# A change to a kernel

A Trainium2 kernel in raw Bass. Each change is traced through the code before it is run; then its result is given, and at the end why.

## The inputs

From the reference program:

~~~python
D_MODEL = 1024
BATCH = 1
SEQ = 512
DEPTH = 1
HEAD_DIM = 64
N_HEADS_SB = 8
N_HEADS_FOX = 8
D_SB = N_HEADS_SB * HEAD_DIM
D_FOX = N_HEADS_FOX * HEAD_DIM
D_FF = 2816
CONV_WIDTH = 3
Q_BLOCK = 128
LN_EPS = 1e-5
DEEPNORM_ALPHA = (2.0 * DEPTH) ** 0.25
DEEPNORM_BETA = (8.0 * DEPTH) ** -0.25
FORGET_BIAS_MEAN = 3.0
SPLIT_SIZES = (D_SB, D_SB, D_SB, D_FOX, D_FOX, D_FOX, N_HEADS_FOX, D_MODEL, D_MODEL)
SPLIT_POINTS = tuple(int(v) for v in np.cumsum(SPLIT_SIZES)[:-1])
N_IN = int(sum(SPLIT_SIZES))
kernel_name = 'hybrid_stickbreak_fox_convglu_deepnorm'
_drawn_inputs = setup_inputs
def setup_inputs(seed: int = 0) -> dict:
    key = jax.random.key(seed)
    ks = jax.random.split(key, 16)
    f32 = jnp.float32
    x = jax.random.normal(ks[0], (BATCH, SEQ, D_MODEL), f32)
    col_scale = np.ones((N_IN,), np.float32)
    bounds = (0,) + SPLIT_POINTS + (N_IN,)
    for idx in (2, 5):
        col_scale[bounds[idx]:bounds[idx + 1]] = DEEPNORM_BETA
    bias_offset = np.zeros((N_IN,), np.float32)
    bias_offset[bounds[6]:bounds[7]] = FORGET_BIAS_MEAN
    w_in = jax.random.normal(ks[1], (DEPTH, D_MODEL, N_IN), f32) * D_MODEL ** -0.5 * jnp.asarray(col_scale)
    b_in = 0.02 * jax.random.normal(ks[2], (DEPTH, N_IN), f32) + jnp.asarray(bias_offset)
    w_proj_sb = jax.random.normal(ks[3], (DEPTH, D_SB, D_MODEL), f32) * D_SB ** -0.5 * DEEPNORM_BETA
    w_proj_fox = jax.random.normal(ks[4], (DEPTH, D_FOX, D_MODEL), f32) * D_FOX ** -0.5 * DEEPNORM_BETA
    w_out = jax.random.normal(ks[5], (DEPTH, D_MODEL, D_MODEL), f32) * D_MODEL ** -0.5 * DEEPNORM_BETA
    ln1_g = 1.0 + 0.02 * jax.random.normal(ks[6], (DEPTH, D_MODEL), f32)
    ln1_b = 0.02 * jax.random.normal(ks[7], (DEPTH, D_MODEL), f32)
    w_up = jax.random.normal(ks[8], (DEPTH, D_MODEL, 2 * D_FF), f32) * D_MODEL ** -0.5
    w_conv = jax.random.normal(ks[9], (DEPTH, CONV_WIDTH, D_FF), f32) * CONV_WIDTH ** -0.5
    b_conv = 0.02 * jax.random.normal(ks[10], (DEPTH, D_FF), f32)
    w_down = jax.random.normal(ks[11], (DEPTH, D_FF, D_MODEL), f32) * D_FF ** -0.5 * DEEPNORM_BETA
    ln2_g = 1.0 + 0.02 * jax.random.normal(ks[12], (DEPTH, D_MODEL), f32)
    ln2_b = 0.02 * jax.random.normal(ks[13], (DEPTH, D_MODEL), f32)
    return {'x': x, 'w_in': w_in, 'b_in': b_in, 'w_proj_sb': w_proj_sb,
            'w_proj_fox': w_proj_fox, 'w_out': w_out, 'ln1_g': ln1_g, 'ln1_b': ln1_b,
            'w_up': w_up, 'w_conv': w_conv, 'b_conv': b_conv, 'w_down': w_down,
            'ln2_g': ln2_g, 'ln2_b': ln2_b}
def setup_inputs(seed=0):
    import zlib
    import numpy as np
    out = dict(_drawn_inputs(seed))
    spreads = {}
    factors = {'ln1_b': 2.741, 'b_conv': 8.0, 'ln2_g': 2.892, 'ln2_b': 2.747}
    for name, (base, spread) in spreads.items():
        noise = np.random.default_rng([zlib.crc32(name.encode()), seed]).standard_normal(out[name].shape)
        drawn = base * np.exp(spread * noise) if base else spread * noise
        out[name] = __import__('jax').numpy.asarray(drawn.astype(out[name].dtype))
    for name, factor in factors.items():
        out[name] = (out[name] * factor).astype(out[name].dtype)
    return out
~~~

## The kernel

This version passes the check below. Parts that the changes do not touch are left out, as marked.

~~~python
import concourse.bass as bass
from concourse import mybir
from contextlib import ExitStack
P = 128
D_MODEL = 1024
SEQ = 512
HEAD_DIM = 64
D_SB = 512
D_FOX = 512
N_FORGET = 8
D_FF = 2816
CONV_WIDTH = 3
LN_EPS = 1e-5
ALPHA = 2.0 ** 0.25
KB = D_MODEL // P
SB = SEQ // P
FB = D_FF // P
PAIRS = D_SB // P
HALVES = 2 * PAIRS
NG = 2 * KB
BIG = 1e30
# ... lines 22 to 29 stand in the diff
W_SLOTS = 4
RESIDENT = 5
COL_QK = 0
COL_G = COL_QK + 4 * PAIRS
COL_F = COL_G + NG
COL_CW = COL_F + 1
COL_CB = COL_CW + CONV_WIDTH * FB
# ... lines 37 to 49 stand in the diff
    ds = bass.ds
    K = 1024
    area_w = (nc.sbuf_base + 63) // 64 * 64
    area_x, area_o, area_g = area_w + 32 * K, area_w + 64 * K, area_w + 96 * K
    area_a, area_c = area_w + 128 * K, area_w + 198 * K
    assert area_c + 5952 + 4 * K <= nc.sbuf_usable_end
    def at(name, shape, dt, offset):
        return nc.alloc_sbuf_tensor_at(name, shape, dt, offset=offset)
# ... lines 58 to 69 left out
    oT_hi = at("oT_hi", [P, KB, SEQ], f32r, area_o)
    oT_lo = at("oT_lo", [P, KB, SEQ], f32r, area_o + 16 * K)
# ... lines 72 to 82 left out
    g_all = at("g_all", [P, NG, SEQ], f32, area_g)
# ... lines 84 to 86 left out
    qk_hi = at("qk_hi", [P, 3, SEQ], f32r, area_a + 16 * K)
    qk_lo = at("qk_lo", [P, 3, SEQ], f32r, area_a + 22 * K)
    q_bias_rows = at("q_bias_rows", [P, 2, SEQ], f32r, area_a + 66 * K)
    k_bias_rows = at("k_bias_rows", [P, 2, SEQ], f32r, area_a + 28 * K)
# ... lines 91 to 108 stand in the diff
    mg_t = at("mg_t", [P, 2, SEQ], f32, area_a + 64 * K)
    aT = at("aT", [P, FB, SEQ], f32, area_a)
    conv = at("conv", [P, 2, SEQ], f32, area_a + 44 * K)
    gelu = at("gelu", [P, 2, SEQ], f32, area_a + 48 * K)
    q_stack = at("q_stack", [P, SEQ], f32r, area_c + 5952)
    k_stack = at("k_stack", [P, SEQ], f32r, area_c + 5952 + 2 * K)
# ... lines 115 to 122 stand in the diff
    q_bias = at("q_bias", [P, 4 * PAIRS], f32, small)
    fx_nmax = at("fx_nmax", [P, SB], f32, small + 64)
# ... lines 125 to 137 left out
    with ExitStack() as ctx:
        ps = ctx.enter_context(nc.psum_tensor("ps", [P, 8 * 512], f32))
        def bank(i):
            return ps[:, 512 * i:512 * (i + 1)]
        SB_PS, FX_PS = 0, 3 * 512
        def sem(name):
            return ctx.enter_context(nc.semaphore(name))
# ... lines 145 to 156 left out
        block_done = sem("block_done")
# ... lines 158 to 160 left out
        v_ready = sem("v_ready")
        f_absed, f_exped, f_lned = sem("f_absed"), sem("f_exped"), sem("f_lned")
        f_mined, f_logged, f_cumed = sem("f_mined"), sem("f_logged"), sem("f_cumed")
        f_split, f_lo_done, f_part, f_ready = sem("f_split"), sem("f_lo_done"), sem("f_part"), sem("f_ready")
        block_read = sem("block_read")
# ... lines 166 to 177 stand in the diff
                                                      sem("fx_normed"))
        fx_w_hi, fx_w_split = sem("fx_w_hi"), sem("fx_w_split")
        o_low_done, o_added = [sem("sb_o_low"), sem("fx_o_low")], [sem("sb_o_added"), sem("fx_o_added")]
        o_hi_done, o_split = [sem("sb_o_hi"), sem("fx_o_hi")], [sem("sb_o_split"), sem("fx_o_split")]
        stack_in = sem("stack_in")
# ... lines 183 to 189 left out
        x1_turned, x1_hi_done, x1_split = sem("x1_turned"), sem("x1_hi_done"), sem("x1_split")
        cv_biased, cv_one, cv_done, gelu_done = sem("cv_biased"), sem("cv_one"), sem("cv_done"), sem("gelu_done")
# ... lines 192 to 198 stand in the diff
        def rows_of(e):
            return slice(HEAD_DIM * e, HEAD_DIM * (e + 1))
# ... lines 201 to 207 left out
        def _(sp):
            def load(n, slot):
                sp.dma_start(w_raw[:, slot, :], w_stream[ds(n, 1), :, :].rearrange("o p c -> p (o c)")
                             if not isinstance(n, int) else w_stream[n, :, :]).then_inc(raw_in[slot], 16)
# ... lines 212 to 227 left out
            def load_when_free(n):
                sp.wait_ge(block_done, n - (W_SLOTS - 1))
                load(n, n % W_SLOTS)
            def stack(e, b):
                src = slice(HEAD_DIM * e, HEAD_DIM * (e + 1))
                k_hi, k_lo = ((qk_hi, 1), (qk_lo, 1)) if b == 0 else ((k_bias_rows, e), (qk_lo, 2))
                for dst, (part, j), low in ((q_stack, (qk_hi, 2 * b), 0), (q_stack, (qk_hi, 2 * b), 1),
                                            (k_stack, k_hi, 0), (k_stack, k_lo, 1)):
                    rows_ = slice(HEAD_DIM * low, HEAD_DIM * (low + 1))
                    sp.dma_start(plain(dst[rows_, :]), plain(part[src, j, :])).then_inc(stack_in, 16)
            for n in range(W_SLOTS, N_PAIR + 3):
                load_when_free(n)
# ... lines 240 to 273 stand in the diff
            for s in range(SB):
                load_when_free(N_UP + s)
                sp.wait_ge(merged, FREE_MERGE + 2 * s + 2)
                sp.dma_start(x1[:, s, :], x_tok[P * s:P * (s + 1), :]).then_inc(tok_in[s], 16)
# ... lines 278 to 305 left out
        def _(pool):
            def low(n, slot):
                pool.wait_ge(hi_ready, n + 1)
                nc.gpsimd.tensor_tensor(w_lo[:, slot, :], w_raw[:, slot, :], plain(w_hi[:, slot, :]),
                                        ALU.subtract).then_inc(lo_ready, 1)
            def v_low(pair):
                for b in range(2):
                    pool.wait_ge(v_hi_done, pair * 2 + (b + 1))
                    nc.gpsimd.tensor_tensor(v_parts[:, b, :, :, 1, :], v_of_pair(pair, b),
                                            plain(v_parts[:, b, :, :, 0, :]), ALU.subtract).then_inc(v_split, 1)
            assert (N_PAIR + 3) % 4 == 0
            with pool.Fori(0, (N_PAIR + 3) // 4) as i:
# ... lines 318 to 330 stand in the diff
                    low(4 * i + (N_MERGE + 1 + j), (N_MERGE + 1 + j) % 4)
                    pool.wait_ge(wout_hi_done, d + 1)
                    row_block = (slice(None), ds(d, 1))
                    nc.gpsimd.tensor_tensor(wout_lo[row_block].rearrange("p o c -> p (o c)"),
                                            wout_raw[row_block].rearrange("p o c -> p (o c)"),
                                            plain(wout_hi[row_block].rearrange("p o c -> p (o c)")),
                                            ALU.subtract).then_inc(wout_split, 1)
# ... lines 338 to 348 left out
        def _(act):
# ... lines 350 to 355 left out
            def high(n, slot, turn, used):
                arrived(n, slot, turn)
                if used is not None:
                    act.wait_ge(block_done, used)
                nc.scalar.activation(w_hi[:, slot, :], w_raw[:, slot, :], ACT.Copy).then_inc(hi_ready, 1)
            def high_in_order(n):
                high(n, n % 4, n // 4, n - 3 if n >= 4 else None)
# ... lines 363 to 383 left out
            def read_qk(pair, j, bank_, done, free):
                act.wait_ge(block_done, done)
                if free is not None:
                    act.wait_ge(qk_split, free)
                bias = (q_bias if j % 2 == 0 else col)[:, ds(pair * 4 + j, 1)]
                nc.scalar.activation(qk_t[:, j % 2, :], bank(bank_), ACT.Identity, bias=bias,
                                     scale=HEAD_DIM ** -0.5 if j % 2 == 0 else 1.0).then_inc(block_read, 1)
            act.wait_ge(const_ready, 1)
# ... lines 392 to 467 stand in the diff
                    nc.scalar.activation(gate, gate, ACT.Sigmoid).then_inc(gated, 1)
                high_in_order(N_MERGE + d + 3)
                act.wait_ge(wout_in[d], 16)
                nc.scalar.activation(wout_hi[:, d, :], wout_raw[:, d, :], ACT.Copy).then_inc(wout_hi_done, 1)
            def root(k):
                act.wait_ge(ln_aggred, k + 1)
                nc.scalar.activation(ln_log[:], bn_mv[:, 1:2], ACT.Ln, bias=ln_eps[:]).then_inc(ln_logged, 1)
# ... lines 475 to 533 left out
        def _(dve):
            def split_lo(out_lo, whole, part_hi):
                return nc.vector.tensor_tensor(out_lo, whole, plain(part_hi), ALU.subtract)
            for k in range(KB):
                dve.wait_ge(xhi_ready, k + 1)
                split_lo(xT_lo[:, k, :], xT_raw[:, k, :], xT_hi[:, k, :]).then_inc(xlo_ready, 1)
# ... lines 540 to 550 stand in the diff
            for i, b in enumerate(V_READ):
                s, br = b // 2, b % 2
                if i < 2 * SB - 1:
                    dve.wait_ge(v_summed, i + 1)
                else:
                    dve.wait_ge(block_done, KB)
                nc.vector.tensor_tensor(v_all[:, s, 512 * br:512 * (br + 1)], bank(b),
                                        vb_row[:, 512 * br:512 * (br + 1)], ALU.add).then_inc(v_ready, 1)
# ... lines 559 to 584 left out
            def select_bias(h, e):
                other = other_rows(e)
                nc.vector.tensor_scalar(q_bias_rows[other, e, :], f_lhs[other, :], col[other, ds(COL_MASK + h, 1)],
                                        None, ALU.mult).then_inc(sel_ready, 1)
            def split_qk(j, m, read):
# ... lines 590 to 599 left out
                if j < 2:
                    lo = split_lo(qk_lo[:, j, :], whole, qk_hi[:, j, :])
                elif j == 2:
                    for r, e in halves:
                        lo = split_lo(q_bias_rows[r, e, :], qk_t[r, 0, :], qk_hi[r, 2, :])
                else:
                    for r, e in halves:
                        lo = split_lo(qk_lo[r, 2, :], qk_t[r, 1, :], k_bias_rows[r, e, :])
                lo.then_inc(qk_split, 1)
# ... lines 609 to 704 stand in the diff
                    dve.wait_ge(block_done, d + (N_MERGE + 1))
                    dve.wait_ge(gated, d * 2 + 2)
# ... lines 707 to 804 left out
        def _(pe):
            def product(out_, lhs, rhs, start=False, stop=False):
                return nc.tensor.matmul(out_, lhs, rhs, start=start, stop=stop, skip_group_check=True)
# ... lines 808 to 813 left out
            def column_block(n, slot, bank_, ks=range(KB)):
                weight_ready(n)
                for k in ks:
                    w = (slice(None), slot, slice(P * k, P * (k + 1)))
                    last = split_product(bank(bank_), w_hi[w], w_lo[w], xT_hi[:, k, :], xT_lo[:, k, :],
                                         k == 0, k == KB - 1)
                if KB - 1 in ks:
                    last.then_inc(block_done, 1)
# ... lines 822 to 848 left out
            for j in range(4):
                if j < 2:
                    pe.wait_ge(v_ready, 2 + j)
                else:
                    pe.wait_ge(block_read, j - 1)
                column_block(N_QK0 + j, (N_QK0 + j) % 4, 6 + j % 2)
            def masked(base, places, branch):
                for o, n_blocks in places:
# ... lines 857 to 966 stand in the diff
                    last.then_inc(block_done, 1)
            def turn(s):
                for half_ in range(2):
                    pe.wait_ge(ln_done, 2 * s + half_ + 1)
                    for k in range(4):
                        c = P * (4 * half_ + k)
                        last = nc.tensor.transpose(bank(2 * s + half_)[:, P * k:P * (k + 1)], x1[:, s, c:c + P],
# ... lines 974 to 1041 left out
            for s in range(SB):
                for half_ in range(2):
                    for f in range(FB - RESIDENT, FB):
# ... lines 1045 to 1047 left out
                        last = down(s, half_, f, a_slot(f), r_hi, r_lo, f - (FB - RESIDENT))
                    last.then_inc(out_done, 1)
V_READ = (0, 6, 7, 1, 2, 3, 4, 5)
# ... lines 1051 to 1062 stand in the diff
    from concourse.bass_utils import run_bass_kernel_spmd
    x2, w_in, b_in = np.asarray(x)[0], np.asarray(w_in)[0], np.asarray(b_in)[0]
    w_out, w_up, w_down = np.asarray(w_out)[0], np.asarray(w_up)[0], np.asarray(w_down)[0]
# ... lines 1066 to 1071 left out
    v_cols = np.concatenate([w_in[:, v_sb:v_sb + D_SB], w_in[:, v_fx:v_fx + D_FOX]], axis=1)
    stream = [v_cols[P * k:P * (k + 1)] for k in range(KB)]
    stream.append(columns(w_in[:, f0:f0 + N_FORGET][:, head_of], 0))
# ... lines 1075 to 1083 stand in the diff
        stream += [columns(w_up, P * f), columns(w_up, D_FF + P * f)]
    stream += [w_down[P * f:P * (f + 1)] for f in range(FB)]
    assert len(stream) == N_BLOCKS
# ... lines 1087 to 1096 left out
    vectors += [b_conv[P * f:P * (f + 1)] for f in range(FB)]
    cols = np.concatenate([np.stack(vectors, axis=1), sel], axis=1)
# ... lines 1099 to 1105 stand in the diff
    arrays = {name: np.ascontiguousarray(value) for name, value in arrays.items()}
    nc = bacc.Bacc("TRN2", target_bir_lowering=False, num_devices=1)
    args = [nc.dram_tensor(name, value.shape, mybir.dt.from_np(value.dtype), kind="ExternalInput").ap()
# ... lines 1109 to 1113 left out
~~~

## The check

Each version is built for the chip and then run in the instruction-level simulator with its race detector on. The run must end, and the outputs must be finite and agree with the reference within bounds. A version can fail by a data race, a semaphore race, a deadlock, NaN or inf, wrong values, a read of memory that it has not written, or a refusal by the build. The simulator fills memory that was never written with NaN and refuses most reads of bytes that still belong to an earlier tile.

## Change 1, to the kernel above

~~~diff
--- before.py
+++ after.py
@@ -22,8 +22,21 @@
 N_F = KB
 N_QK0 = N_F + 1
 N_PAIR = N_QK0 + 4
-N_LAST = N_PAIR + 8 * (PAIRS - 1)
-N_MERGE = N_LAST + 4
+def fills_of_halves():
+    fills, gate = [], 0
+    for h in range(HALVES):
+        if h % 2 == 1 and h < HALVES - 1:
+            fills.append([("qk", j) for j in range(4)])
+        else:
+            n = 4 if h == HALVES - 2 else 3
+            fills.append([("gate", gate + i) for i in range(n)])
+            gate += n
+    assert gate == NG
+    return fills
+FILLS = fills_of_halves()
+FIRST = [N_PAIR + sum(map(len, FILLS[:h])) for h in range(HALVES + 1)]
+SHARES = {4: (5, 12, 8, 7), 3: (5, 9, 5, 5)}
+N_MERGE = FIRST[HALVES]
 N_UP = N_MERGE + KB
 N_DOWN = N_UP + 2 * FB
 N_BLOCKS = N_DOWN + FB
@@ -37,13 +50,10 @@
 COL_SEL = COL_CB + FB
 COL_MASK = COL_SEL + 6
 N_COLS = COL_MASK + N_FORGET
-SB_OFF = [0, 640, 1024, 512]
-FX_OFF = [896, 1024, 512, 0]
+KEY_OFF = [0, 640, 1024, 512]
+QUERY_OFF = [896, 1024, 512, 0]
 FLAT = 1280
-SB_MASKED = [(0, 1), (512, 2), (1024, 1)]
-FX_MASKED = [(384, 1), (768, 2), (1152, 1)]
-LATER_OFF = [0, 3 * P]
-LATER = 5 * P
+MASKED = [(384, 1), (768, 2), (1152, 1)]
 def layer(nc, xT, x_tok, w_stream, w_out, cols, rows, square, out):
     f32, f32r, bf16 = mybir.dt.float32, mybir.dt.float32r, mybir.dt.bfloat16
     ACT, ALU, AX = mybir.ActivationFunctionType, mybir.AluOpType, mybir.AxisListType
@@ -91,18 +101,16 @@
     qk_t = at("qk_t", [P, 2, SEQ], f32, area_a + 32 * K)
     v_parts = at("v_parts", [P, 2, SB, 2, 2, HEAD_DIM], f32r, area_a + 36 * K)
     sb_t = at("sb_t", [P, FLAT], f32, area_a + 44 * K)
-    sb_lo = at("sb_lo", [P, FLAT], f32r, area_a + 44 * K)
-    sb_hi = at("sb_hi", [P, FLAT], f32r, area_a + 49 * K)
-    o_low = [at("sb_o_low", [P, SEQ], f32, area_a + 44 * K), at("fx_o_low", [P, SEQ], f32, area_a + 54 * K)]
-    o_sum = [at("sb_o_sum", [P, SEQ], f32, area_a + 46 * K), at("fx_o_sum", [P, SEQ], f32, area_a + 56 * K)]
+    sb_r = at("sb_r", [P, FLAT], f32, area_a + 49 * K)
+    sb_hi = at("sb_hi", [P, FLAT], f32r, area_a + 44 * K)
+    sb_lo = at("sb_lo", [P, FLAT], f32r, area_a + 49 * K)
+    o_low = [at("sb_o_low", [P, SEQ], f32, area_a + 64 * K), at("fx_o_low", [P, SEQ], f32, area_a + 54 * K)]
+    o_sum = [at("sb_o_sum", [P, SEQ], f32, area_a + 64 * K), at("fx_o_sum", [P, SEQ], f32, area_a + 56 * K)]
     fx_p = at("fx_p", [P, FLAT], f32, area_a + 54 * K)
     fx_hi = at("fx_hi", [P, FLAT], f32r, area_a + 54 * K)
     fx_lo = at("fx_lo", [P, FLAT], f32r, area_a + 59 * K)
-    later = at("later", [P, LATER], f32, area_a + 59 * K)
-    later_lo = at("later_lo", [P, LATER], f32r, area_a + 59 * K)
-    later_hi = at("later_hi", [P, LATER], f32r, area_a + 59 * K + 4 * LATER)
     vb_row = at("vb_row", [P, 1024], f32, area_a + 44 * K)
-    sq_raw = at("sq_raw", [P, 5, P], f32, area_a + 54 * K)
+    sq_raw = at("sq_raw", [P, 3, P], f32, area_a + 54 * K)
     wout_hi = at("wout_hi", [P, KB, D_MODEL], f32r, area_a)
     wout_raw = at("wout_raw", [P, KB, D_MODEL], f32, area_a + 32 * K)
     wout_lo = at("wout_lo", [P, KB, D_MODEL], f32r, area_a + 32 * K)
@@ -115,8 +123,6 @@
     f_lhs = at("f_lhs", [P, SEQ], f32, area_c)
     col = at("col", [P, N_COLS], f32, area_c + 2048)
     ident = at("ident", [P, P], f32, area_c + 2048 + 576)
-    neg_tri = at("neg_tri", [P, P], f32r, area_c + 2624 + 512)
-    neg_one = at("neg_one", [P, P], f32r, area_c + 2624 + 1024)
     ident_bf = at("ident_bf", [P, P], bf16, area_c + 2624 + 1536)
     mask_bf = at("mask_bf", [P, 2, 2, P], bf16, area_c + 2624 + 1792)
     small = area_c + 2624 + 2816
@@ -166,12 +172,9 @@
         qk_hi_done, qk_split = sem("qk_hi_done"), sem("qk_split")
         v_hi_done, v_split = sem("v_hi_done"), sem("v_split")
         sel_ready = sem("sel_ready")
-        sb_scored, sb_summed, sb_mixed = sem("sb_scored"), sem("sb_summed"), sem("sb_mixed")
-        sb_absed, sb_exped, sb_lned, sb_weighed = (sem("sb_absed"), sem("sb_exped"), sem("sb_lned"),
-                                                   sem("sb_weighed"))
-        sb_soft, sb_soft_hi, sb_soft_split = sem("sb_soft"), sem("sb_soft_hi"), sem("sb_soft_split")
-        later_part, later_summed = sem("later_part"), sem("later_summed")
-        later_hi_done, later_split = sem("later_hi_done"), sem("later_split")
+        sb_scored, sb_turned, sb_mixed = sem("sb_scored"), sem("sb_turned"), sem("sb_mixed")
+        sb_absed, sb_relued, sb_exped, sb_lned = sem("sb_absed"), sem("sb_relued"), sem("sb_exped"), sem("sb_lned")
+        sb_summed, sb_logged, sb_weighed = sem("sb_summed"), sem("sb_logged"), sem("sb_weighed")
         sb_w_hi, sb_w_split = sem("sb_w_hi"), sem("sb_w_split")
         fx_scored, fx_turned, fx_mixed = sem("fx_scored"), sem("fx_turned"), sem("fx_mixed")
         fx_maxed, fx_exped, fx_inverted, fx_normed = (sem("fx_maxed"), sem("fx_exped"), sem("fx_inverted"),
@@ -192,7 +195,6 @@
         act_ready, a_hi_done, a_split = sem("act_ready"), sem("a_hi_done"), sem("a_split")
         STACK = 4 * 16
         N_RESIDENT = N_BLOCKS - RESIDENT
-        FREE = 1
         FREE_MERGE = 4
         FREE_ACT = 2
         block = ctx.enter_context(nc.Block())
@@ -240,34 +242,24 @@
                 if n == N_PAIR + 1:
                     sp.wait_ge(qk_split, 2)
                     stack(0, 0)
-            def half(pair, e, turn, first):
-                h = pair * 2 + e
-                for k in range(4):
-                    m = first + 3 + k
-                    sp.wait_ge(block_done, turn + (m - 3))
-                    load(turn + m, m % 4)
+            for h in range(HALVES):
+                pair, e = h // 2, h % 2
+                for k in range(len(FILLS[h])):
+                    load_when_free(FIRST[h] + 3 + k)
                     if k == 0:
                         sp.wait_ge(sb_scored, h + 1)
                         sp.wait_ge(qk_split, pair * 4 + 4)
                         stack(e, 1)
-                sp.wait_ge(fx_scored, h + FREE + 1)
-                if e == 1:
-                    sp.wait_ge(qk_split, (pair + 1) * 4 + 2)
-                stack(1 - e, 0)
-            with sp.Fori(0, PAIRS - 1) as pair:
-                for e in range(2):
-                    half(pair, e, pair * 8, N_PAIR + 4 * e)
-            load_when_free(N_LAST + 3)
-            sp.wait_ge(sb_scored, HALVES - 1)
-            stack(1, 0)
-            for n in range(N_LAST + 4, N_LAST + 7):
-                load_when_free(n)
-            load_when_free(N_MERGE + 3)
-            sp.wait_ge(fx_mixed, HALVES + FREE)
+                if h < HALVES - 1:
+                    sp.wait_ge(fx_scored, h + 1)
+                    sp.wait_ge(qk_split, (h + 1) // 2 * 4 + 2)
+                    stack(1 - e, 0)
+            assert FIRST[HALVES] == N_MERGE
+            sp.wait_ge(fx_mixed, HALVES)
             for k in range(KB):
                 if k == 3:
-                    sp.wait_ge(o_split[0], HALVES + FREE)
-                    sp.wait_ge(o_split[1], HALVES + FREE)
+                    sp.wait_ge(o_split[0], HALVES)
+                    sp.wait_ge(o_split[1], HALVES)
                 sp.dma_start(wout_raw[:, k, :], w_out[P * k:P * (k + 1), :]).then_inc(wout_in[k], 16)
                 if k % 2 == 1:
                     load_when_free(N_MERGE + 4 + k // 2)
@@ -318,13 +310,12 @@
                 for j in range(4):
                     low(4 * i + j, j)
             pool.wait_ge(v_ready, 2 * SB)
-            with pool.Fori(0, PAIRS - 1) as pair:
-                v_low(pair)
-                for j in range(8):
-                    low(pair * 8 + (N_PAIR + 3 + j), j % 4)
-            v_low(PAIRS - 1)
-            for n in range(N_LAST + 3, N_MERGE + 1):
-                low(n, n % 4)
+            for h in range(HALVES):
+                if h % 2 == 0:
+                    v_low(h // 2)
+                for n in range(FIRST[h] + 3, FIRST[h + 1] + 3):
+                    if n <= N_MERGE:
+                        low(n, n % 4)
             with pool.Fori(0, 2) as i:
                 for j in range(4):
                     d = 4 * i + j
@@ -392,76 +383,70 @@
             for j in range(4):
                 high_in_order(N_QK0 + j + 3)
                 read_qk(0, j, 6 + j % 2, N_QK0 + j + 1, j - 1 if j >= 2 else None)
-            def read_block(pair, place, blocks, n):
-                kind, index, bank_ = blocks[place]
+            def read_fill(h, k):
+                kind, index = FILLS[h][k]
                 if kind == "gate":
-                    act.wait_ge(block_done, n + 1)
-                    nc.scalar.activation(g_all[:, ds(index, 1), :].rearrange("p o c -> p (o c)"), bank(bank_),
-                                         ACT.Identity, bias=col[:, ds(COL_G + index, 1)]).then_inc(block_read, 1)
+                    act.wait_ge(block_done, FIRST[h] + k + 1)
+                    nc.scalar.activation(g_all[:, index, :], bank(fill_bank(h, k)), ACT.Identity,
+                                         bias=col[:, COL_G + index:COL_G + index + 1]).then_inc(block_read, 1)
                 else:
-                    read_qk(pair + 1, index, bank_, n + 1, (pair + 1) * 4 + (index - 1))
-            def half(pair, e, blocks, n0, highs):
-                h = pair * 2 + e
-                at_place = {pl: n0 + k for k, pl in enumerate(sorted(blocks))}
-                act.wait_ge(o_split[0], h + FREE)
+                    pair = h // 2 + 1
+                    read_qk(pair, index, fill_bank(h, k), FIRST[h] + k + 1, pair * 4 + (index - 1))
+            def fill(h, k):
+                if k < len(FILLS[h]):
+                    if FIRST[h] + k + 3 < N_MERGE + 3:
+                        high_in_order(FIRST[h] + k + 3)
+                    read_fill(h, k)
+            def half(h):
+                pair, e = h // 2, h % 2
+                scores = ps[:, SB_PS:SB_PS + FLAT]
+                if h > 0:
+                    act.wait_ge(sb_w_split, h)
+                    act.wait_ge(sb_mixed, h)
                 act.wait_ge(sb_scored, h + 1)
-                nc.scalar.activation(sb_t[:], ps[:, SB_PS:SB_PS + FLAT], ACT.Abs).then_inc(sb_absed, 1)
+                nc.scalar.activation(sb_t[:], scores, ACT.Abs).then_inc(sb_absed, 1)
+                nc.scalar.activation(sb_r[:], scores, ACT.Relu).then_inc(sb_relued, 1)
                 act.wait_ge(sb_absed, h + 1)
                 nc.scalar.activation(sb_t[:], sb_t[:], ACT.Exp, scale=-1.0).then_inc(sb_exped, 1)
                 act.wait_ge(sb_exped, h + 1)
                 nc.scalar.activation(sb_t[:], sb_t[:], ACT.Ln, bias=1.0).then_inc(sb_lned, 1)
                 if e == 0:
-                    act.wait_ge(sb_mixed, h + FREE)
-                    act.wait_ge(fx_mixed, h + FREE)
+                    if h > 0:
+                        act.wait_ge(fx_mixed, h)
                     for b in range(2):
                         nc.scalar.activation(v_parts[:, b, :, :, 0, :], v_of_pair(pair, b),
                                              ACT.Copy).then_inc(v_hi_done, 1)
-                if 0 in blocks:
-                    highs(0)
-                    read_block(pair, 0, blocks, at_place[0])
-                act.wait_ge(o_split[1], h + FREE)
+                fill(h, 0)
+                act.wait_ge(sb_logged, h + 1)
+                nc.scalar.activation(sb_t[:], sb_t[:], ACT.Exp).then_inc(sb_weighed, 1)
+                if h > 0:
+                    act.wait_ge(o_split[1], h)
                 act.wait_ge(fx_maxed, h * SB + SB)
                 for r in range(SB):
-                    off, width = FX_OFF[r], P * (r + 1)
+                    off, width = QUERY_OFF[r], P * (r + 1)
                     nc.scalar.activation(fx_p[:, off:off + width], ps[:, FX_PS + off:FX_PS + off + width], ACT.Exp,
                                          bias=fx_nmax[:, r:r + 1],
                                          accum_out=fx_sum[:, r:r + 1]).then_inc(fx_exped, 1)
-                if 1 in blocks:
-                    highs(1)
-                    read_block(pair, 1, blocks, at_place[1])
-                act.wait_ge(sb_summed, h + 1)
-                nc.scalar.activation(sb_t[:], ps[:, SB_PS:SB_PS + FLAT], ACT.Exp).then_inc(sb_weighed, 1)
-                if 2 in blocks:
-                    highs(2)
-                    read_block(pair, 2, blocks, at_place[2])
+                fill(h, 1)
+                act.wait_ge(sb_turned, h + 1)
+                nc.scalar.activation(sb_hi[:], scores, ACT.Copy).then_inc(sb_w_hi, 1)
+                fill(h, 2)
                 act.wait_ge(fx_turned, h + 1)
                 nc.scalar.activation(fx_hi[:], ps[:, FX_PS:FX_PS + FLAT], ACT.Copy).then_inc(fx_w_hi, 1)
-                if 3 in blocks:
-                    highs(3)
-                    read_block(pair, 3, blocks, at_place[3])
+                fill(h, 3)
                 for b, mixed in ((0, sb_mixed), (1, fx_mixed)):
-                    act.wait_ge(mixed, h + FREE + 1)
+                    act.wait_ge(mixed, h + 1)
+                    if b == 0 and h > 0:
+                        act.wait_ge(o_split[0], h)
                     nc.scalar.activation(o_low[b][HEAD_DIM * e:HEAD_DIM * (e + 1), :],
                                          ps[HEAD_DIM:P, 512 * (6 + b):512 * (7 + b)], ACT.Copy
                                          ).then_inc(o_low_done[b], 1)
             act.wait_ge(v_ready, 2 * SB)
-            act.sem_inc(sb_weighed, FREE)
-            act.sem_inc(fx_exped, FREE * SB)
-            with act.Fori(0, PAIRS - 1) as pair:
-                for e in range(2):
-                    n0 = pair * 8 + (N_PAIR + 4 * e)
-                    def highs(place, n0=n0, e=e):
-                        m = N_PAIR + 4 * e + place + 3
-                        high(None, m % 4, pair * 2 + m // 4, pair * 8 + (m - 3))
-                    half(pair, e, loop_blocks(pair)[e], n0, highs)
-            for e in range(2):
-                def highs(place, e=e):
-                    n = N_LAST + 2 * e + (place // 2) + 3
-                    high_in_order(n)
-                half(PAIRS - 1, e, LAST_BLOCKS[e], N_LAST + 2 * e, highs)
+            for h in range(HALVES):
+                half(h)
             table(SET_SIGMOID)
-            act.wait_ge(sb_mixed, HALVES + FREE)
-            act.wait_ge(fx_mixed, HALVES + FREE)
+            act.wait_ge(sb_mixed, HALVES)
+            act.wait_ge(fx_mixed, HALVES)
             for d in range(KB):
                 for b in range(2):
                     gate = g_all[:, d + KB * b, :]
@@ -540,11 +525,9 @@
             dve.wait_ge(const_in, 48)
             nc.vector.tensor_scalar(q_bias[:], col[:, COL_QK:COL_QK + 4 * PAIRS], HEAD_DIM ** -0.5, None,
                                     ALU.mult)
-            nc.vector.tensor_copy(neg_tri[:], sq_raw[:, 1, :])
-            nc.vector.tensor_copy(neg_one[:], sq_raw[:, 2, :])
             nc.vector.tensor_copy(ident_bf[:], sq_raw[:, 0, :])
             for side in range(2):
-                nc.vector.tensor_copy(mask_bf[:, :, side, :], sq_raw[:, 3:5, :])
+                nc.vector.tensor_copy(mask_bf[:, :, side, :], sq_raw[:, 1:3, :])
             nc.vector.memset(ln_eps[:], LN_EPS)
             nc.vector.memset(f_zero[:], 0.0).then_inc(const_ready, 1)
             dve.wait_ge(vb_in, 16)
@@ -609,96 +592,65 @@
             select_bias(0, 0)
             for j in range(4):
                 split_qk(j, j, j + 1)
-            def split_next(pair, j):
+            def split_next(h, j):
+                if h % 2 == 0 or FILLS[h][0][0] != "qk":
+                    return
+                pair = h // 2 + 1
                 if j < 2:
-                    dve.wait_ge(sb_scored, pair * 2 + 2)
+                    dve.wait_ge(sb_scored, h + 1)
                 else:
-                    dve.wait_ge(fx_scored, pair * 2 + (2 + FREE))
-                split_qk(j, pair * 4 + (4 + j), pair * 8 + (4 + 4 + j + 1))
-            def fx_max(h):
-                dve.wait_ge(fx_scored, h + FREE + 1)
-                dve.wait_ge(fx_exped, h * SB + FREE * SB)
+                    dve.wait_ge(fx_scored, h + 1)
+                split_qk(j, pair * 4 + j, FIRST[h] - N_QK0 + j + 1)
+            def half(h):
+                pair, e = h // 2, h % 2
+                dve.wait_ge(sb_relued, h + 1)
+                dve.wait_ge(sb_lned, h + 1)
                 for r in range(SB):
-                    off, width = FX_OFF[r], P * (r + 1)
+                    keys = slice(QUERY_OFF[r], QUERY_OFF[r] + P * (r + 1))
+                    nc.vector.tensor_tensor_scan(sb_t[:, keys][:, ::-1], sb_t[:, keys][:, ::-1], sb_r[:, keys][:, ::-1],
+                                                 0.0, ALU.add, ALU.add).then_inc(sb_summed, 1)
+                dve.wait_ge(sb_summed, (h + 1) * SB)
+                nc.vector.tensor_tensor(sb_t[:], ps[:, SB_PS:SB_PS + FLAT], sb_t[:],
+                                        ALU.subtract).then_inc(sb_logged, 1)
+                dve.wait_ge(fx_scored, h + 1)
+                if h > 0:
+                    dve.wait_ge(fx_exped, h * SB)
+                for r in range(SB):
+                    off, width = QUERY_OFF[r], P * (r + 1)
                     nc.vector.tensor_reduce(fx_nmax[:, r:r + 1], ps[:, FX_PS + off:FX_PS + off + width], AX.X,
                                             ALU.max, negate=True).then_inc(fx_maxed, 1)
-            def half(pair, e, qk):
-                h = pair * 2 + e
-                last = isinstance(pair, int)
-                if last:
-                    fx_max(h)
-                    if e == 0:
-                        select_bias(h + 1, 1)
-                dve.wait_ge(sb_lned, h + 1)
-                nc.vector.scalar_tensor_tensor(sb_t[:], ps[:, SB_PS:SB_PS + FLAT], 0.0, sb_t[:], ALU.max,
-                                               ALU.add).then_inc(sb_soft, 1)
-                dve.wait_ge(sb_soft, h + 1)
-                nc.vector.tensor_copy(sb_hi[:], sb_t[:]).then_inc(sb_soft_hi, 1)
-                nc.vector.tensor_tensor(later[:, LATER_OFF[1] + P:LATER_OFF[1] + 2 * P],
-                                        sb_t[:, SB_OFF[2] + P:SB_OFF[2] + 2 * P], sb_t[:, SB_OFF[3]:SB_OFF[3] + P],
-                                        ALU.add).then_inc(later_part, 1)
-                nc.vector.tensor_copy(later[:, LATER_OFF[1]:LATER_OFF[1] + P],
-                                      sb_t[:, SB_OFF[2]:SB_OFF[2] + P]).then_inc(later_part, 1)
-                nc.vector.tensor_copy(later[:, 0:P], sb_t[:, SB_OFF[1]:SB_OFF[1] + P]).then_inc(later_part, 1)
-                dve.wait_ge(later_part, h * 3 + 3)
-                nc.vector.tensor_tensor(later[:, P:3 * P], sb_t[:, SB_OFF[1] + P:SB_OFF[1] + 3 * P],
-                                        later[:, LATER_OFF[1]:LATER_OFF[1] + 2 * P],
-                                        ALU.add).then_inc(later_summed, 1)
-                dve.wait_ge(sb_soft_hi, h + 1)
-                dve.wait_ge(later_summed, h + 1)
-                split_lo(sb_lo[:], sb_t[:], sb_hi[:]).then_inc(sb_soft_split, 1)
-                nc.vector.tensor_copy(later_hi[:], later[:]).then_inc(later_hi_done, 1)
-                dve.wait_ge(later_hi_done, h + 1)
-                split_lo(later_lo[:], later[:], later_hi[:]).then_inc(later_split, 1)
-                if not last:
-                    fx_max(h)
+                if h < HALVES - 1:
                     select_bias(h + 1, 1 - e)
-                if qk:
-                    split_next(pair, 0)
-                dve.wait_ge(fx_exped, h * SB + (FREE + 1) * SB)
-                dve.wait_ge(fx_normed, h * SB + FREE * SB)
+                split_next(h, 0)
+                dve.wait_ge(fx_exped, h * SB + SB)
+                if h > 0:
+                    dve.wait_ge(fx_normed, h * SB)
                 nc.vector.reciprocal(fx_rec[:], fx_sum[:]).then_inc(fx_inverted, 1)
                 dve.wait_ge(fx_inverted, h + 1)
                 for r in range(SB):
-                    off, width = FX_OFF[r], P * (r + 1)
+                    off, width = QUERY_OFF[r], P * (r + 1)
                     nc.vector.tensor_scalar(fx_p[:, off:off + width], fx_p[:, off:off + width],
                                             fx_rec[:, r:r + 1], None, ALU.mult).then_inc(fx_normed, 1)
-                if qk:
-                    split_next(pair, 1)
-                dve.wait_ge(sb_weighed, h + FREE + 1)
-                nc.vector.tensor_copy(sb_hi[:], sb_t[:]).then_inc(sb_w_hi, 1)
+                split_next(h, 1)
                 dve.wait_ge(sb_w_hi, h + 1)
-                split_lo(sb_lo[:], sb_t[:], sb_hi[:]).then_inc(sb_w_split, 1)
-                if qk:
-                    split_next(pair, 2)
+                split_lo(sb_lo[:], ps[:, SB_PS:SB_PS + FLAT], sb_hi[:]).then_inc(sb_w_split, 1)
+                split_next(h, 2)
                 dve.wait_ge(fx_w_hi, h + 1)
                 split_lo(fx_lo[:], ps[:, FX_PS:FX_PS + FLAT], fx_hi[:]).then_inc(fx_w_split, 1)
-                if qk:
-                    split_next(pair, 3)
+                split_next(h, 3)
                 rows_ = slice(HEAD_DIM * e, HEAD_DIM * (e + 1))
                 for b in range(2):
-                    where = (rows_, ds(pair + PAIRS * b, 1))
-                    o_hi = oT_hi[where].rearrange("p o c -> p (o c)")
+                    o_hi, o_lo = oT_hi[rows_, pair + PAIRS * b, :], oT_lo[rows_, pair + PAIRS * b, :]
                     dve.wait_ge(o_low_done[b], h + 1)
                     nc.vector.tensor_tensor(o_sum[b][rows_, :], ps[0:HEAD_DIM, 512 * (6 + b):512 * (7 + b)],
                                             o_low[b][rows_, :], ALU.add).then_inc(o_added[b], 1)
-                    dve.wait_ge(o_added[b], h + FREE + 1)
+                    dve.wait_ge(o_added[b], h + 1)
                     nc.vector.tensor_copy(o_hi, o_sum[b][rows_, :]).then_inc(o_hi_done[b], 1)
                     dve.wait_ge(o_hi_done[b], h + 1)
-                    split_lo(oT_lo[where].rearrange("p o c -> p (o c)"), o_sum[b][rows_, :],
-                             o_hi).then_inc(o_split[b], 1)
-            dve.sem_inc(fx_normed, FREE * SB)
-            dve.sem_inc(fx_w_split, FREE)
-            dve.sem_inc(o_split[0], FREE)
-            dve.sem_inc(o_split[1], FREE)
-            dve.sem_inc(o_added[0], FREE)
-            dve.sem_inc(o_added[1], FREE)
+                    split_lo(o_lo, o_sum[b][rows_, :], o_hi).then_inc(o_split[b], 1)
+            for h in range(HALVES):
+                half(h)
             dve.sem_inc(merged, FREE_MERGE)
-            with dve.Fori(0, PAIRS - 1) as pair:
-                for e in range(2):
-                    half(pair, e, e == 1)
-            for e in range(2):
-                half(PAIRS - 1, e, False)
             with dve.Fori(0, 2) as i:
                 for j in range(4):
                     d = 4 * i + j
@@ -857,110 +809,84 @@
                     mask = mask_bf[:, branch, 0:n_blocks, :].rearrange("p s c -> p (s c)")
                     last = product(ps[:, base + o:base + o + P * n_blocks], ident_bf[:], mask)
                 return last
-            def half(pair, e, blocks, turn, first):
-                h = pair * 2 + e
-                n0 = turn + first
-                b0 = turn + (first - N_QK0)
+            def half(h):
+                pair, e = h // 2, h % 2
                 hd = slice(HEAD_DIM * e, HEAD_DIM * (e + 1))
-                order = sorted(blocks)
-                shares = (KB,) * 4 if len(order) == 4 else LAST_SHARES
+                blocks, shares = FILLS[h], SHARES[len(FILLS[h])]
+                read_before = FIRST[h] - N_QK0
                 def fill(place):
                     at_, end = sum(shares[:place]), sum(shares[:place + 1])
                     while at_ < end:
                         k, row = at_ // KB, at_ % KB
                         rows_ = range(row, min(KB, row + end - at_))
-                        bank_ = blocks[order[k]][2]
+                        bank_ = fill_bank(h, k)
                         if row == 0 and k < 2:
-                            pe.wait_ge(o_added[bank_ - 6], h + FREE)
-                            pe.wait_ge(block_read, 3 + bank_ - 6)
+                            pe.wait_ge(block_read, read_before)
+                            if h > 0:
+                                pe.wait_ge(o_added[bank_ - 6], h)
                         elif row == 0:
-                            pe.wait_ge(block_read, b0 + (k - 1))
-                        column_block(n0 + k, (first + k) % 4, bank_, rows_)
+                            pe.wait_ge(block_read, read_before + k - 1)
+                        column_block(FIRST[h] + k, (FIRST[h] + k) % 4, bank_, rows_)
                         at_ += len(rows_)
+                def turned(base, weights):
+                    for r in range(SB):
+                        for c in range(r + 1):
+                            o = base + KEY_OFF[c] + P * (r - c)
+                            last = nc.tensor.transpose(
+                                ps[:, o:o + P], weights[:, QUERY_OFF[r] + P * c:QUERY_OFF[r] + P * (c + 1)], ident[:])
+                    return last
                 pe.wait_ge(qk_split, pair * 4 + 2)
-                pe.wait_ge(sb_weighed, h + FREE)
-                pe.wait_ge(v_ready, 2 * SB)
-                pe.wait_ge(f_mined, 1)
-                pe.wait_ge(f_absed, 1)
-                last_pair = isinstance(pair, int)
-                pe.wait_ge(stack_in, h * (2 * STACK) + STACK if not (last_pair and e == 1) else h * (2 * STACK))
-                for r in range(SB):
-                    o = SB_PS + SB_OFF[r]
-                    product(ps[:, o:o + P * (SB - r)], k_stack[:, P * r:P * (r + 1)], q_stack[:, P * r:SEQ],
-                            start=r < 3)
-                for r in range(SB):
-                    o = SB_PS + SB_OFF[r]
-                    product(ps[:, o:o + P * (SB - r)], qk_hi[hd, 1, P * r:P * (r + 1)], qk_lo[hd, 0, P * r:SEQ])
-                last = masked(SB_PS, SB_MASKED, 0)
-                last.then_inc(sb_scored, 1)
+                if h == 0:
+                    pe.wait_ge(v_ready, 2 * SB)
+                    pe.wait_ge(f_mined, 1)
+                    pe.wait_ge(f_absed, 1)
+                else:
+                    pe.wait_ge(sb_w_split, h)
+                pe.wait_ge(stack_in, h * (2 * STACK) + STACK)
+                for q, k, first in ((q_stack[:], k_stack[:], True), (qk_lo[hd, 0, :], qk_hi[hd, 1, :], False)):
+                    for r in (3, 2, 1, 0):
+                        o, width = SB_PS + QUERY_OFF[r], P * (r + 1)
+                        product(ps[:, o:o + width], q[:, P * r:P * (r + 1)], k[:, 0:width], start=first and r > 0)
+                masked(SB_PS, MASKED, 0).then_inc(sb_scored, 1)
                 fill(0)
                 pe.wait_ge(qk_split, pair * 4 + 4)
-                pe.wait_ge(fx_w_split, h + FREE)
+                if h > 0:
+                    pe.wait_ge(fx_w_split, h)
                 pe.wait_ge(sel_ready, h + 1)
-                for r in (3, 2, 1, 0):
-                    o, width = FX_PS + FX_OFF[r], P * (r + 1)
-                    product(ps[:, o:o + width], q_bias_rows[:, e, P * r:P * (r + 1)], k_bias_rows[:, e, 0:width],
-                            start=r > 0)
-                if last_pair:
-                    high_products = [(qk_hi[hd, 2, :], k_bias_rows[hd, e, :]), (qk_hi[hd, 2, :], qk_lo[hd, 2, :])]
-                else:
-                    pe.wait_ge(stack_in, h * (2 * STACK) + 2 * STACK)
-                    high_products = [(q_stack[:], k_stack[:])]
-                for q, k in high_products:
+                pe.wait_ge(stack_in, h * (2 * STACK) + 2 * STACK)
+                for q, k, first in ((q_bias_rows[:, e, :], k_bias_rows[:, e, :], True), (q_stack[:], k_stack[:], False)):
                     for r in (3, 2, 1, 0):
-                        o, width = FX_PS + FX_OFF[r], P * (r + 1)
-                        product(ps[:, o:o + width], q[:, P * r:P * (r + 1)], k[:, 0:width])
-                last = masked(FX_PS, FX_MASKED, 1)
-                last.then_inc(fx_scored, 1)
+                        o, width = FX_PS + QUERY_OFF[r], P * (r + 1)
+                        product(ps[:, o:o + width], q[:, P * r:P * (r + 1)], k[:, 0:width], start=first and r > 0)
+                masked(FX_PS, MASKED, 1).then_inc(fx_scored, 1)
                 fill(1)
-                pe.wait_ge(sb_soft_split, h + 1)
-                for part in (sb_hi, sb_lo):
-                    for o in range(0, FLAT, 512):
-                        end = min(o + 512, FLAT)
-                        product(ps[:, SB_PS + o:SB_PS + end], neg_tri[:], part[:, o:end])
-                pe.wait_ge(later_split, h + 1)
-                for part, soft in ((later_hi, sb_hi), (later_lo, sb_lo)):
-                    for r, rhs in ((0, part[:, 0:3 * P]), (1, part[:, LATER_OFF[1]:LATER]),
-                                   (2, soft[:, SB_OFF[3]:SB_OFF[3] + P])):
-                        o = SB_PS + SB_OFF[r] + P
-                        last = product(ps[:, o:o + P * (SB - 1 - r)], neg_one[:], rhs)
-                last.then_inc(sb_summed, 1)
+                pe.wait_ge(sb_weighed, h + 1)
+                turned(SB_PS, sb_t).then_inc(sb_turned, 1)
                 fill(2)
-                pe.wait_ge(fx_normed, h * SB + (FREE + 1) * SB)
-                for r in range(SB):
-                    for c in range(r + 1):
-                        o = FX_PS + SB_OFF[c] + P * (r - c)
-                        last = nc.tensor.transpose(ps[:, o:o + P], fx_p[:, FX_OFF[r] + P * c:FX_OFF[r] + P * (c + 1)],
-                                                   ident[:])
-                last.then_inc(fx_turned, 1)
+                pe.wait_ge(fx_normed, (h + 1) * SB)
+                turned(FX_PS, fx_p).then_inc(fx_turned, 1)
                 fill(3)
                 pe.wait_ge(v_split, pair * 2 + 2)
-                for b, split, ready, hi, lo, mixed in ((0, sb_w_split, h + 1, sb_hi, sb_lo, sb_mixed),
-                                                       (1, fx_w_split, h + FREE + 1, fx_hi, fx_lo, fx_mixed)):
-                    pe.wait_ge(split, ready)
-                    pe.wait_ge(block_read, b0 + (len(order) - 1 + b))
+                for b, split, hi, lo, mixed in ((0, sb_w_split, sb_hi, sb_lo, sb_mixed),
+                                                (1, fx_w_split, fx_hi, fx_lo, fx_mixed)):
+                    pe.wait_ge(split, h + 1)
+                    pe.wait_ge(block_read, read_before + len(blocks) - 1 + b)
                     for r in range(SB):
                         v = v_parts[:, b, r, e, :, :].rearrange("p t d -> p (t d)")
                         for part in (hi, lo):
                             last = product(ps[:, 512 * (6 + b) + P * r:512 * (7 + b)], v,
-                                           part[:, SB_OFF[r]:SB_OFF[r] + P * (SB - r)],
+                                           part[:, KEY_OFF[r]:KEY_OFF[r] + P * (SB - r)],
                                            start=r == 0 and part is hi, stop=r == SB - 1 and part is lo)
                     last.then_inc(mixed, 1)
-            pe.sem_inc(sb_mixed, FREE)
-            pe.sem_inc(fx_mixed, FREE)
-            pe.sem_inc(fx_scored, FREE)
-            with pe.Fori(0, PAIRS - 1) as pair:
-                for e in range(2):
-                    half(pair, e, loop_blocks(pair)[e], pair * 8, N_PAIR + 4 * e)
-            for e in range(2):
-                half(PAIRS - 1, e, LAST_BLOCKS[e], 0, N_LAST + 2 * e)
+            for h in range(HALVES):
+                half(h)
             with pe.Fori(0, 2) as i:
                 for j in range(4):
                     weight_ready(4 * i + (N_MERGE + j))
                     pe.wait_ge(merged, 4 * i + (j + 1))
                     for k in (0, 1, 2, 4, 5, 6, 3, 7):
                         if j == 0 and k % PAIRS == PAIRS - 1:
-                            pe.wait_ge(o_split[k // PAIRS], HALVES + FREE)
+                            pe.wait_ge(o_split[k // PAIRS], HALVES)
                         w = (slice(None), (N_MERGE + j) % 4, slice(P * k, P * (k + 1)))
                         last = split_product(bank(MERGE_BANKS[j] + k // PAIRS), w_hi[w], w_lo[w], oT_hi[:, k, :],
                                              oT_lo[:, k, :], k % PAIRS == 0, k % PAIRS == PAIRS - 1)
@@ -1051,12 +977,8 @@
 MERGE_BANKS = (0, 2, 4, 6)
 DOWN_BANKS = ((4, 5), (6, 7), (0, 1), (2, 3))
 SET_SIGMOID, SET_LN_EXP, SET_GELU = 2, 6, 10
-def loop_blocks(pair):
-    gates = {pl: ("gate", pair * 4 + pl, 6 + pl % 2) for pl in range(4)}
-    next_qk = {pl: ("qk", pl, 6 + pl % 2) for pl in range(4)}
-    return gates, next_qk
-LAST_SHARES = (0, 11, 2, 3)
-LAST_BLOCKS = [{1: ("gate", NG - 4 + 2 * e, 6), 3: ("gate", NG - 3 + 2 * e, 7)} for e in range(2)]
+def fill_bank(h, k):
+    return 6 + (k + len(FILLS[h])) % 2
 def kernel(x, w_in, b_in, w_proj_sb, w_proj_fox, w_out, ln1_g, ln1_b, w_up, w_conv, b_conv, w_down, ln2_g, ln2_b):
     import numpy as np
     import concourse.bacc as bacc
@@ -1075,9 +997,9 @@
     qk = lambda p: [columns(w_in, c + P * p) for c in (q_sb, k_sb, q_fx, k_fx)]
     gate = lambda g: columns(w_in, g0 + P * g)
     stream += qk(0)
-    for p in range(PAIRS - 1):
-        stream += [gate(4 * p + j) for j in range(4)] + qk(p + 1)
-    stream += [gate(g) for g in range(NG - 4, NG)]
+    for h in range(HALVES):
+        next_qk = qk(h // 2 + 1) if FILLS[h][0][0] == "qk" else None
+        stream += [next_qk[i] if kind == "qk" else gate(i) for kind, i in FILLS[h]]
     for d in range(KB):
         stream += [columns(w_proj, P * d)]
     for f in range(FB):
@@ -1099,7 +1021,7 @@
     v_bias = np.concatenate([b_in[v_sb:v_sb + D_SB], b_in[v_fx:v_fx + D_FOX]])
     rows = np.stack([v_bias] + [np.asarray(a)[0] for a in (ln1_g, ln1_b, ln2_g, ln2_b)])
     a, b = np.arange(P)[:, None], np.arange(P)[None, :]
-    square = np.stack([a == b, -(a >= b).astype(np.float32), -np.ones((P, P)), -BIG * (a >= b), -BIG * (b > a)],
+    square = np.stack([a == b, -BIG * (b >= a), -BIG * (b > a)],
                       axis=1).astype(np.float32)
     arrays = {"xT_in": x2.T.reshape(KB, P, SEQ), "x_tok_in": x2, "w_stream_in": np.stack(stream),
               "w_out_in": w_out, "cols_in": cols, "rows_in": rows, "square_in": square}
~~~

### Trace

1. Hunks in order.
 - Constants: `FILLS`, `FIRST`, `SHARES` replace `N_LAST`; one layout pair `KEY_OFF`/`QUERY_OFF`; a single `MASKED`.
 - Buffers: `sb_r` is new at 49K, `sb_hi` moves to 44K (over `sb_t`), `sb_lo` to 49K, `o_low[0]` and `o_sum[0]` share 64K, and `later*`, `neg_tri`, `neg_one` go. `sq_raw` shrinks to 3 blocks.
 - Semaphores: `sb_soft*` and `later*` go; `sb_relued`, `sb_logged`, `sb_turned` arrive; `sb_summed` now counts 4 a half. `FREE` goes.
 - SP: one unrolled loop over 8 halves replaces the loop and the tail loads.
 - Pool: `low` per half, `v_low` per pair.
 - ACT: Abs, Relu, Exp, Ln, then Exp, PSUM copies, and fills.
 - DVE: reverse scan, subtract, split of PSUM.
 - PE: query-major scores for both branches, `turned`, fills by share, mix.
 - Host: stream order from `FILLS`, `square` of 3 blocks.

2. Fill counts. h=0..7 give lengths 3,4,3,4,3,4,4,3: h=6 takes 4 gates, h=7 takes 3, and odd h<7 take qk. Gates are 3+3+3+4+3=16=`NG`. N_PAIR=8+1+4=13, so `FIRST`=13,16,20,23,27,30,34,38,41 and `N_MERGE`=41, equal to the old 37+4. The shares sum to 32 and 24, which is 8 rows a block. The host stream follows the same list, so block numbers agree.

3. Score layout in PSUM. r=3 takes 0–512 (bank 0), r=2 512–896, r=0 896–1024 (bank 1), r=1 1024–1280 (bank 2). The order is 3,2,1,0 with `start=first and r > 0`. Does r=0 accumulate stale data without a start? r=2's start has cleared bank 1's bits, and the Trainium skill's PSUM page says a matmul without `first_mm` overwrites where the bit is clear. `MASKED` 384, 768(2), 1152 are the diagonal blocks of r=3, r=2 with r=0, and r=1. Right.

4. Arithmetic. The log weight is s_j minus the sum of softplus over keys from j up. The scan yields state + ln(1+exp(-|s|)) + relu(s) from the right, which is that sum. A masked key has s≈-1e30: exp gives 0, ln 0, relu 0, so it adds nothing and its final Exp is 0. The mask `-BIG * (b >= a)` has partition a as query, so it is strict; `mask_bf` branch 0 is `sq_raw[:, 1]`. The values agree with stick breaking.

5. Aliases. `sb_hi` over `sb_t`: ACT writes it after `act.wait_ge(sb_turned, h + 1)`, when the transposes have read `sb_t`. `sb_lo` over `sb_r`: DVE writes it after `sb_w_hi`, far behind `sb_summed` (h+1)*4. The next Abs waits `sb_w_split` h and `sb_mixed` h. `o_low[0]` at 64K–66K waits `o_split[0]` h; `fx_lo` ends at 64K and `q_bias_rows` begins at 66K. `mg_t` also covers 64K, but its first writer waits on a merge product, and PE holds that for `o_split` 8. No overlap is unordered in the printed lines.

6. PSUM readers. ACT reads banks 0–2 (Abs, Relu); DVE subtracts after `sb_relued`; PE transposes after `sb_weighed`; ACT copies after `sb_turned`; DVE splits after `sb_w_hi`; the next scores wait `sb_w_split`. This is a single chain, so no two engines share a bank. The FX side runs `fx_maxed`, `fx_exped`, `fx_normed`, `fx_turned`, `fx_w_hi`, `fx_w_split` in the same manner.

7. Fill banks. `fill_bank` gives 7,6,7 for length 3 and 6,7,6,7 for length 4. At row 0, k<2 waits for all earlier reads and `o_added`; k>=2 waits `read_before + k - 1`, which is block k-2 read. The mix in bank 6 waits len-1 reads, and bank 7 waits all. Closed.

8. Does a middle half, h=3 (FIRST 23, qk), close a cycle? PE's fill(0) and fill(1) reach 17 rows: blocks 23 and 24 done, 25 begun after `block_read` +1, which ACT's fill(3,0) supplies before it waits for `sb_logged`. DVE's subtract needs no fill. Split j=0 needs that read, j=1 the read in ACT's fill(3,1), and each SP load n waits `block_done` n-3, met by then. A length-3 half has ACT's fill(h,1) waiting on PE's fill(2), whose last rows of that block follow PE's wait for `sb_weighed`, issued earlier. These halves run.

9. Stacks. `stack_in` is 64 at first, then h*128+64 and (h+1)*128; each next stack waits `sb_scored` or `fx_scored`. It agrees with PE's waits, and no second group is in flight during a wait.

10. Weight loads, counted by block. Before the halves, `range(W_SLOTS, N_PAIR + 3)` brings the loads to n=15. The new loop does `load_when_free(FIRST[h] + 3 + k)`: h=0 loads 16–18, h=1 19–22, and so on; h=7 loads 41, 42, 43. Then come `assert FIRST[HALVES] == N_MERGE` and the `wout_raw` loop, whose loads are `N_MERGE + 4 + k // 2`: 45, 46, 47, 48. After it come `N_UP + s` = 49 on. Who loads n=44? The removed line `load_when_free(N_MERGE + 3)` did, between 43 and 45. No printed line now does.

11. Is block 44 needed? It is the merge weight for d=3. ACT at d=0 calls `high_in_order(N_MERGE + d + 3)`, which is high(44, slot 0, turn 11). `arrived` is in left-out lines, but it takes slot and turn, and each load increments `raw_in[slot]` by 16. Slot 0 has had loads 0,4,...,40: 11 loads, value 176, where the twelfth is needed (192). The next slot-0 load is n=48, at wout k=7, and waits `block_done` 45, so block 44 must already be done.

12. Can block 44 finish otherwise? PE at i=0, j=3 calls `weight_ready(44)`, which needs the high part that ACT cannot make and the low part that Pool makes only after `hi_ready` 45. ACT is FIFO and stays at d=0, so `wout_hi` stops as well. SP gets through load 45 (block_done 42) only if the merge starts, and cannot pass 48. SP waits on PE, PE on ACT, ACT on SP: a closed cycle, on every schedule.

13. Remaining places. Pool's range reaches n=41 and its merge loop begins at 42, so no gap there. ACT's highs run 16–43 and then from 44, again whole. Only the SP sequence has a hole. The reversed slices of the scan keep both inputs at the same partitions; the Trainium skill does not say whether the builder accepts a negative slice, which leaves a small chance of refusal.

14. Weighing. The attention halves appear ordered and numerically right. The missing load of block 44 is certain and is met at the first merge step, with ACT waiting on `raw_in[0]` for a transfer that only follows its own result. The forecast is a deadlock.

Verdict before the run: it deadlocks (chance of passing: 3 in 100).

### Result

The version deadlocked.

~~~text
DeadlockException: Deadlock detected!
simulate(): machine quiescent with 5 timeline(s) still parked — deadlock:
  Core 0: ACT waits for SP, SP waits for PE, PE waits for PL, PL waits for ACT.
  The program has branches, so an instruction said to be still to come may never run.
  Core 0: ACT is stuck at I-1145 (EventSemaphore, just before kernel.py:351): raw_in0 (Sem100) is 176 and must be >= 192. SP I-336 (DMACopy, kernel.py:212) would add 16, but comes 3 instructions after I-332, where SP is stuck; 4 more instructions would add to it.
  Core 0: SP is stuck at I-332 (DMACopy, kernel.py:212): block_done (Sem142) is 43 and must be >= 44. PE I-4232 (Matmult, kernel.py:759) adds 1 on each pass of its loop, and PE is stuck in that loop at I-4267; 20 more instructions would add to it.
  Core 0: PE is stuck at I-4267 (RegisterAlu, just before kernel.py:759): lo_ready (Sem139) is 43 and must be >= 44. PL I-590 (TensorTensor, kernel.py:301) adds 1 on each pass of its loop, and PL is stuck in that loop at I-5300; 12 more instructions would add to it.
  Core 0: PL is stuck at I-5300 (FusedRegOps, just before kernel.py:325): wout_hi_done (Sem140) is 0 and must be >= 1. ACT I-1148 (Activation, kernel.py:456) would add 1, but comes 2 instructions after I-1145, where ACT is stuck; 7 more instructions would add to it.
  Core 0: DVE is stuck at I-2003 (RegisterAlu, just before kernel.py:661): gated (Sem194) is 2 and must be >= 4. ACT I-1149 (Activation, kernel.py:453) would add 1, but comes 3 instructions after I-1145, where ACT is stuck; 13 more instructions would add to it.
~~~

## Trying a fix

Step 10 found this: no line loads block 44. Steps 11 and 12 give the message's ACT line, raw_in0 176 against 192. SP's 43 against 44 is load 47, PE's lo_ready 44 is block 43, and PL waits for wout_hi_done 1, all behind ACT. SP must load 44 before 45.

~~~diff
--- before.py
+++ after.py
@@ -256,4 +256,5 @@
                     stack(1 - e, 0)
             assert FIRST[HALVES] == N_MERGE
+            load_when_free(N_MERGE + 3)
             sp.wait_ge(fx_mixed, HALVES)
             for k in range(KB):
~~~

Load 44 waits for block_done 41, which the last half's fills reach without the merge, and slot 0 then holds the finished block 40. It raises raw_in0 to 192, so ACT passes d=0 and load 48 keeps its turn. No space or semaphore is added. The remaining risk is a race or wrong value in the rewritten halves, or past the merge, where the first run never arrived; the printed waits and aliases appear closed. Chance of passing: 86 in 100.

The patched version passed the check.

The pass confirms that the one added load ends the deadlock and that nothing behind it fails the check; the patched version was not run on a chip. The patch cures the fault. It restores the fourth merge-weight load at its old place, takes back no other part of the change, and gives up no overlap that the failing version could have completed. The printed load counts show no second gap.

## Why change 1 failed

The rule comes from the code: every `load` adds 16 to its slot's semaphore, and `arrived` is called with the slot's turn, so the loads into each slot must cover that slot's blocks in order, without a gap. Before the change, the single line `load_when_free(N_MERGE + 3)` bridged the half loads and the `wout_raw` loop.

A chip would hang too: these waits are in the program, and the Trainium skill's page on debugging hangs names unsatisfiable semaphore waits as a cause. The failing version was not run on a chip.

The trace in hindsight. The forecast of a deadlock was right, and steps 10 and 11 decided it.

Step 12 finds that the waits close but not where the engines park. "PE at i=0, j=3 calls `weight_ready(44)`" is true of the code, but the run does not reach it: PE halts at j=2, block 43. Its chain "PE on ACT" skips Pool, which stands between them, waiting for `wout_hi_done` before it can do `low` for block 43. SP does not pass 48, as step 12 says, but it already stops at load 47.

Step 13's doubt about the reversed scan slices is settled for the build, since the program ran in the simulator. Step 14's view that the halves are ordered and numerically right is borne out by the patched version's pass. Steps 11 and 12 leaned on the left-out bodies of `arrived` and `weight_ready`; the message bears out the slot count.

To carry over. When a sequence of streamed loads is re-cut into pieces, list the block numbers each piece issues and look for a gap at every seam, especially beside a deleted single load; then count each slot's increments against its consumer's wait.
